# A change to a kernel

A Trainium2 kernel in raw Bass. Each change is traced through the code before it is run; then its result is given, and at the end why.

## The inputs

From the reference program:

~~~python
D_MODEL = 2048
BATCH = 1
SEQ = 256
DEPTH = 1
N_HEADS = 16
QK_NOPE_DIM = 128
QK_ROPE_DIM = 64
QK_HEAD_DIM = QK_NOPE_DIM + QK_ROPE_DIM
V_HEAD_DIM = 128
Q_LORA_RANK = 512
KV_LORA_RANK = 512
ROPE_THETA = 10000.0
Q_BLOCK = 128
POOL_WINDOWS = (2, 4, 8, 16)
POOL_GROUPS = 4
POOL_GROUP_DIM = D_MODEL // 8
POOL_WIDTH = POOL_GROUPS * POOL_GROUP_DIM
N_BRANCHES = 2
D_FF = (8 * D_MODEL + 3 * 256 - 1) // (3 * 256) * 256
EPS = 1e-6
IN_SPLITS = (Q_LORA_RANK, KV_LORA_RANK, QK_ROPE_DIM, POOL_WIDTH, N_BRANCHES * D_MODEL)
D_IN = sum(IN_SPLITS)
CHUNK = 64
SB_HEADS = 8
SB_HEAD_DIM = 128
SB_WIDTH = SB_HEADS * SB_HEAD_DIM
SGU_GROUPS = 8
SGU_GROUP_DIM = 128
SGU_WIDTH = SGU_GROUPS * SGU_GROUP_DIM
SGU_LEN = 128
D_FF_2 = 4 * D_MODEL
IN_COLS = 3 * SB_WIDTH + 2 * SGU_WIDTH + 2 * D_MODEL
_drawn_inputs = setup_inputs
def setup_inputs(seed=0):
    out = dict(first_inputs(seed))
    for name, value in second_inputs(seed + 1).items():
        if name != "x":
            out[name + "_2"] = value
    return out
def setup_inputs(seed=0):
    import zlib
    import numpy as np
    out = dict(_drawn_inputs(seed))
    spreads = {}
    factors = {'attn_norm_g': 4.413,
     'b_gate': 8.0,
     'q_a_norm_g': 8.0,
     'kv_a_norm_g': 8.0,
     'q_norm_g': 8.0,
     'k_norm_g': 8.0,
     'pool_scale': 14.532,
     'ffn_norm_g': 12.816,
     'g_q_2': 200.0,
     'g_k_2': 200.0,
     'sgu_ln_g_2': 38.384,
     'sgu_ln_b_2': 200.0,
     'b_spatial_2': 31.616,
     'g_mix_2': 5.24,
     'g_ff_2': 8.0}
    for name, (base, spread) in spreads.items():
        noise = np.random.default_rng([zlib.crc32(name.encode()), seed]).standard_normal(out[name].shape)
        drawn = base * np.exp(spread * noise) if base else spread * noise
        out[name] = __import__('jax').numpy.asarray(drawn.astype(out[name].dtype))
    for name, factor in factors.items():
        out[name] = (out[name] * factor).astype(out[name].dtype)
    return out
~~~

## The kernel

This version passes the check below. Parts that the changes do not touch are left out, as marked.

~~~python
import numpy as np
import concourse.bass as bass
from concourse import mybir
F32 = mybir.dt.float32
F32R = mybir.dt.float32r
I32 = mybir.dt.int32
ALU = mybir.AluOpType
ACT = mybir.ActivationFunctionType
AX = mybir.AxisListType
P = 128
TOK = 2
S = TOK * P
D = 2048
KC = D // P
N = 512
# ... lines 16 to 24 left out
COL_POOL = COL_KR + ROPE
COL_GATE = COL_POOL + POOL
PAIRS = HEADS // 2
SM_SCALE = QK ** -0.5
# ... lines 29 to 38 left out
RAW = 4
SPLIT = 4
LEAD = 4
LO_CREDIT = 2 * RAW
# ... lines 43 to 48 stand in the diff
C_END = 944
TWO_PI = 2 * np.pi
PI_1 = 6.28125
PI_2 = float(np.float32(np.round((TWO_PI - PI_1) * 2 ** 21) / 2 ** 21))
# ... lines 53 to 79 left out
class At:
    def __init__(self, name, i=0):
        gran = panel = 0
        for stage, turns, panels in PLAN:
            sizes = [k // 2 for k, _ in panels]
            if stage == name:
                break
            gran += turns * sum(sizes)
            panel += turns * len(panels)
        self.i, self.panels = i, panels
        self.gran0, self.panel0 = gran, panel
        self.starts = [sum(sizes[:p]) for p in range(len(sizes) + 1)]
        self.per = self.starts[-1]
        assert turns == 1 or self.per % (2 * RAW) == 0
    def gran(self, p, k=0):
        return self.i * self.per + (self.gran0 + self.starts[p] + k)
    def slot(self, p, k=0):
        return (self.gran0 + self.starts[p] + k) % SPLIT
    def raw_slot(self, p, k=0):
        return (self.gran0 + self.starts[p] + k) // 2 % RAW
    def loads(self, p, k=0):
        gran = self.gran0 + self.starts[p] + k
        return self.i * (16 * self.per // (2 * RAW)) + 16 * (gran // (2 * RAW) + (gran < KR_END))
    def end(self, p):
        return self.gran(p, self.panels[p][0] // 2)
    def panel(self, p):
        return self.i * len(self.panels) + (self.panel0 + p)
    def pair(self, p):
        return (self.panel0 + p) % 2
def two_blocks(nc, x, positions, attn_norm_g, w_in, b_gate, q_a_norm_g, w_q_b, kv_a_norm_g, w_kv_b,
# ... lines 110 to 113 left out
    at_byte = [(nc.sbuf_base + 31) // 32 * 32]
    def place(name, shape, dtype=F32, offset=None):
        size = 4 * int(np.prod(shape[1:]))
        if offset is None:
            offset = at_byte[0]
            at_byte[0] += (size + 31) // 32 * 32
        return nc.alloc_sbuf_tensor_at(name, shape, dtype, offset=offset)
    xres = place("xres", [P, TOK, D])
    lhs_hi = place("lhs_hi", [P, KC, S], F32R)
    lhs_lo = place("lhs_lo", [P, KC, S], F32R)
    raw = place("raw", [P, RAW, 4, N])
    w_hi = place("w_hi", [P, SPLIT, 2, N], F32R)
    w_lo = place("w_lo", [P, SPLIT, 2, N], F32R)
# ... lines 127 to 132 stand in the diff
    low_lo = place("low_lo", [P, 8, S], F32R)
    qk_t = place("qk_t", [P, 16, S], offset=low_at)
    con = place("con", [P, C_END])
    cols = place("cols", [P, 16])
    small = place("small", [P, 96])
    cosd = place("cosd", [P, TOK, ROPE])
    sind = place("sind", [P, TOK, ROPE])
    krr = place("krr", [P, TOK, ROPE])
    pos_i = place("pos_i", [P, TOK], I32)
    gain_t = place("gain_t", [P, KC])
# ... lines 143 to 148 stand in the diff
    def part(start, *shape):
        size = int(np.prod(shape))
        ap = arena[:, start:start + size]
        if len(shape) == 2:
            return ap.rearrange("p (a b) -> p a b", a=shape[0])
        if len(shape) == 3:
            return ap.rearrange("p (a b c) -> p a b c", a=shape[0], b=shape[1])
        return ap
# ... lines 157 to 182 left out
    squares = xres[:, 0, 0:TOK * 2 * QK].rearrange("p (t h d) -> p t h d", t=TOK, h=2)
    rope_a = part(4096, TOK, 2, ROPE)
    rope_b = part(4352, TOK, 2, ROPE)
    gain_q = part(5120, QK)
    gain_k = part(5312, QK)
# ... lines 188 to 193 stand in the diff
    us_t = part(1024, 4, 4 * TOK, 32)
    low_x = [part(0, 4, 4 * TOK, 32), part(2048, 4, 4 * TOK, 32)]
    low_t = [part(1024, 4, 4 * TOK, 32), part(3072, 4, 4 * TOK, 32)]
    turn_x = [turn_in, part(2048, 4, 4 * TOK, 32)]
# ... lines 198 to 233 left out
    x_inv = small[:, 72:74]
# ... lines 235 to 241 left out
    pairs = [nc.alloc_psum_tensor(f"pair{i}", [P, TOK, N], F32) for i in range(2)]
    aux = nc.alloc_psum_tensor("aux", [P, 4, N], F32)
    third = aux[:, 2:4, :]
    tail_bank = [pairs[1][:, 0, :], pairs[1][:, 1, :], aux[:, 0, :]]
    sem = nc.alloc_semaphore
    raw_loaded = [sem(f"raw_loaded{r}") for r in range(RAW)]
    hi_ready = sem("hi_ready")
    lo_ready = sem("lo_ready")
    gran_used = sem("gran_used")
    evac_done = sem("evac_done")
# ... lines 252 to 265 left out
    sumsq = sem("sumsq")
# ... lines 267 to 270 left out
    lhs_ready = sem("lhs_ready")
# ... lines 272 to 309 left out
    act_ready = sem("act_ready")
    hid_ready = sem("hid_ready")
    row_flipped = sem("row_flipped")
    row_moved = [sem(f"row_moved{i}") for i in range(2)]
    half_moved = [sem(f"half_moved{i}") for i in range(2)]
    flipped = sem("flipped")
    moving = sem("moving")
# ... lines 317 to 322 stand in the diff
    ws_ready = sem("ws_ready")
    sgu_mm = sem("sgu_mm")
    keys_copied = sem("keys_copied")
# ... lines 326 to 335 left out
    a_ready = sem("a_ready")
    out_done = sem("out_done")
    tail_mm = sem("tail_mm")
# ... lines 339 to 344 stand in the diff
    with block:
        @block.sync
        def _(sp):
            def load(at, p, w, col, row0=0, groups=None, skipped=0):
                kch, n = at.panels[p]
                for g in range(kch // 4) if groups is None else groups:
                    k = 2 * g
                    sp.wait_ge(lo_ready, at.gran(p, k) + 2 - skipped)
                    rows = w[bass.ds(row0 + g * 4 * P, 4 * P), bass.ds(col, n)]
                    sp.dma_start(raw[:, at.raw_slot(p, k), :, 0:n],
                                 rows.rearrange("(c p) n -> p c n", p=P)
                                 ).then_inc(raw_loaded[at.raw_slot(p, k)], 16)
            def move_half(n):
                sp.wait_ge(row_flipped, n + 1)
                r, f, kq = BLOCKS[n - 2]
                sp.wait_ge(lhs_ready, 8 * f + 2 * kq + 2)
# ... lines 361 to 366 left out
            for b in range(4):
                blk = slice(b * N, (b + 1) * N)
                if b == 0:
                    sp.dma_start(xres[:, 0, blk], x[0, 0:P, blk]).then_inc(x_first, 16)
                    sp.dma_start(xres[:, 1, blk], x[0, P:S, blk]).then_inc(x_loaded[0], 16)
                else:
                    sp.dma_start(xres[:, :, blk], token_rows(x[0])[:, :, blk]).then_inc(x_loaded[b], 16)
                if b < 2:
                    rows = w1[b * 4 * P:(b + 1) * 4 * P, COL_POOL:COL_POOL + N].rearrange("(c p) n -> p c n", p=P)
                    sp.dma_start(raw[:, b, 0:2, :], rows[:, 0:2]).then_inc(raw_first[b], 16)
                    sp.dma_start(raw[:, b, 2:4, :], rows[:, 2:4]).then_inc(raw_loaded[b], 16)
# ... lines 378 to 380 left out
            sp.dma_start(kr_raw, w1[:, COL_KR:COL_KR + P].rearrange("(c p) n -> p c n", p=P)).then_inc(kr_loaded, 16)
# ... lines 382 to 386 left out
            def move_p(u):
                sp.wait_ge(p_flipped, u)
# ... lines 389 to 398 left out
            def move_qk(u):
                sp.wait_ge(qk_flipped, u)
# ... lines 401 to 422 left out
            sp.wait_ge(qk_done, 1)
            sp.wait_ge(av_done, PAIRS - 1)
            sp.dma_start(xres[:, 0, :], x[0, 0:P, :]).then_inc(x_again, 16)
            sp.dma_start(xres[:, 1, 0:1536], x[0, P:S, 0:1536]).then_inc(x_again, 16)
# ... lines 427 to 429 left out
            load(at, 1, w_out[0], N, groups=[0])
            move_half(3)
            load(at, 1, w_out[0], N, groups=[1, 2, 3])
            for p in range(2, 4):
                load(at, p, w_out[0], p * N)
            at = At("ffn_first")
            load(at, 0, w_ffn_gate[0], 0)
# ... lines 437 to 445 stand in the diff
                ffn_block(At("ffn", i), i)
            ffn_block(At("ffn_last"), NB1 - 2)
            for j in range(4):
                load(At("ffn_last"), 6 + j, w_ffn_down[0], j * N, (NB1 - 1) * N)
            starts = (0, SB, COL_VS, COL_U, 2 * SB)
            at = At("in2")
            load(at, 0, w2, 0, groups=[0])
            for b in range(4):
                load(at, (b + 1) // 4, w2, (b + 1) // 4 * N, groups=[(b + 1) % 4])
# ... lines 455 to 486 left out
            last = At("ffn2_last")
            for j in range(3):
                sp.wait_ge(evac_done, last.panel(5 + j) + 1 + EVAC_CREDIT)
                sp.dma_start(token_rows(out[0])[:, :, j * N:(j + 1) * N],
                             xres[:, :, j * N:(j + 1) * N]).then_inc(out_done, 16)
            for n, (t, c0, c1) in enumerate(TAIL):
                sp.wait_ge(tail_rows, n + 1)
# ... lines 494 to 496 left out
        def _(pool):
# ... lines 498 to 517 left out
            pool.wait_ge(lo_ready, At("in").gran(KR, KC // 2 - 1) + 1 + LO_CREDIT)
# ... lines 519 to 528 left out
            with pool.Fori(1, PAIRS) as u:
# ... lines 530 to 532 left out
                pool.sem_inc(moving, 1)
# ... lines 534 to 538 left out
                pool.sem_inc(moving, 1)
# ... lines 540 to 543 left out
            def move(b, first=False, src=turn_in, dst=turn_out):
                pool.wait_ge(flipped, b + 1)
                if not first:
                    pool.wait_ge(moved_taken, b)
                pool.sem_inc(moving, 1)
                for f in range(4):
                    for a in range(4):
                        pool.dma_start(dst[f * 32:(f + 1) * 32, a], src[a * 32:(a + 1) * 32, f]
                                       ).then_inc(moved, 16)
            def move_rows(n):
                pool.wait_ge(row_flipped, n + 1)
                if n >= 2:
                    r, f, kq = BLOCKS[n - 2]
                    pool.wait_ge(lhs_ready, 8 * f + 2 * kq + 2)
                for f in range(2 if HALVED[n] else 4):
# ... lines 559 to 575 stand in the diff
            to_all(ln_g, sgu_ln_g_2[0], "ln")
            to_all(ln_b, sgu_ln_b_2[0], "ln")
            pool.dma_start(ws_raw, w_spatial_2[0].rearrange("g i j -> i g j")).then_inc(loaded["ln"], 16)
            for b in range(T_QK, T_US):
                move(b)
            for b in range(T_US, T_US + 2):
                move(b, False, us_x, us_t)
# ... lines 583 to 589 left out
        def _(act):
            def hi(at, p, k0, k1, after_panel=None):
                for k in range(k0, k1):
                    width = at.panels[p][1] if after_panel is None else after_panel
                    act.wait_ge(raw_loaded[at.raw_slot(p, k)], at.loads(p, k))
                    act.wait_ge(gran_used, at.gran(p, k) + 1)
                    h = (at.gran0 + at.starts[p] + k) % 2
                    nc.scalar.activation(w_hi[:, at.slot(p, k), :, 0:width],
                                         raw[:, at.raw_slot(p, k), 2 * h:2 * h + 2, 0:width],
                                         ACT.Copy).then_inc(hi_ready, 1)
            def panel_done(at, p):
                act.wait_ge(gran_used, at.end(p) + SPLIT)
# ... lines 602 to 604 left out
            def squares_of(b, at=None, p=None):
                if at is not None:
                    act.wait_ge(evac_done, at.panel(p) + 1 + EVAC_CREDIT)
# ... lines 608 to 611 left out
                if b == 3:
                    act.sem_inc(sumsq, 1)
# ... lines 614 to 618 left out
            def first_half(b):
                act.wait_ge(raw_first[b], 16)
                act.wait_ge(gran_used, at.gran(0, 2 * b) + 1)
# ... lines 622 to 677 left out
            def low_squares(p):
                panel_done(at, p)
                for t in range(TOK):
                    nc.scalar.activation(junk, pairs[at.pair(p)][:, t, :], ACT.Square,
                                         scale=x_inv[:, t:t + 1], accum_out=cq_ss[:, t:t + 1])
# ... lines 683 to 756 left out
            def attend_c(u):
                act.wait_ge(max_ready, u)
                for h in range(2):
                    for t in range(TOK):
                        c = slice(0, P) if t == 0 else slice(P, 3 * P)
                        nc.scalar.activation(probs[:, h, c], probs[:, h, c], ACT.Exp,
                                             scale=SM_SCALE, bias=row_max[:, 2 * t + h:2 * t + h + 1],
# ... lines 764 to 836 left out
            at, nxt = At("out"), At("ffn_first")
# ... lines 838 to 844 left out
            def hid_turn(b, c0=0, first=0):
                act.wait_ge(moved, (b + first) * 256 + 256)
                nc.scalar.activation(hid_rows(low_hi, c0), turn_out.rearrange("p a n i -> p n a i"),
                                     ACT.Copy).then_inc(hid_hi_ready, 1)
            def gate_function(at, p, b, func, src):
                panel_done(at, p)
                act.wait_ge(hid_ready, b + 1)
# ... lines 852 to 857 stand in the diff
            x_norm(11)
# ... lines 859 to 882 stand in the diff
            squares_of(1, at, 7)
            hi(at, 6, 8, 10)
            moved_block(8, 0, at.gran(6) + SPLIT)
            squares_of(2, at, 8)
            hi(at, 6, 10, 12)
            moved_block(9, 1, at.gran(6) + SPLIT)
            squares_of(3, at, 9)
            hi(nxt, 0, 4, 6)
# ... lines 891 to 905 left out
            def qk_moved(b):
                act.wait_ge(moved, 256 * (T_QK + b + 1))
                nc.scalar.activation(hid_rows(qk_t, 4 * b), turn_out.rearrange("p a n i -> p n a i"),
                                     ACT.Copy).then_inc(moved_taken, 1)
# ... lines 910 to 912 left out
            for p in range(1, 10):
                panel_done(at, p - 1)
                src = pairs[at.pair(p - 1)]
                if p <= 4:
                    act.wait_ge(qk2_sq, 2 * p - 1)
                    for t in range(TOK):
                        nc.scalar.activation(qk_sq[:, t, :], src[:, t, :], ACT.Square,
                                             scale=x_inv[:, t:t + 1])
# ... lines 921 to 1036 left out
        def _(dve):
            v = nc.vector
            def lo(at, p, k0, k1, width=None):
                for k in range(k0, k1):
                    n = at.panels[p][1] if width is None else width
                    h = (at.gran0 + at.starts[p] + k) % 2
                    dve.wait_ge(hi_ready, at.gran(p, k) + 1)
                    v.tensor_tensor(w_lo[:, at.slot(p, k), :, 0:n],
                                    raw[:, at.raw_slot(p, k), 2 * h:2 * h + 2, 0:n],
                                    w_hi[:, at.slot(p, k), :, 0:n].bitcast(F32),
                                    ALU.subtract).then_inc(lo_ready, 1)
            def panel_done(at, p):
                dve.wait_ge(gran_used, at.end(p) + SPLIT)
# ... lines 1050 to 1414 left out
            def add_x(at, p, col, pair=None):
                panel_done(at, p)
                xs = xres[:, :, col:col + N]
                ps = pairs[at.pair(p) if pair is None else pair][:]
                v.tensor_tensor(xs, xs, ps, ALU.add)
                dve.drain().then_inc(evac_done, 1)
# ... lines 1421 to 1426 left out
            dve.sem_inc(evac_done, 2)
            dve.wait_ge(av_stored, PAIRS)
            refill(8, 3)
            dve.sem_inc(side_go, 1)
# ... lines 1431 to 1464 left out
            def hid_turn(b, c0=0):
                dve.wait_ge(hid_hi_ready, b + 1)
                v.tensor_tensor(hid_rows(low_lo, c0), turn_out.rearrange("p a n i -> p n a i"),
                                hid_rows(low_hi, c0).bitcast(F32), ALU.subtract).then_inc(moved_taken, 1)
            def flip(b, src, dst=turn_in):
                if b is not None:
                    dve.wait_ge(moved, b * 256)
# ... lines 1472 to 1477 stand in the diff
                    v.scalar_tensor_tensor(hid[:, t, :], pairs[at.pair(p)][:, t, :], x_inv[:, t:t + 1],
                                           act_f[:, t, :], ALU.mult, ALU.mult)
                dve.drain().then_inc(evac_done, 1)
            def times_up(at, p, b):
                panel_done(at, p)
                for t in range(TOK):
                    v.scalar_tensor_tensor(hid[:, t, :], pairs[at.pair(p)][:, t, :], x_inv[:, t:t + 1],
                                           hid[:, t, :], ALU.mult, ALU.mult)
                dve.drain().then_inc(evac_done, 1)
                dve.sem_inc(hid_ready, 1)
                flip(b, by_chunk(hid))
            dve.drain()
            dve.sem_inc(side_go, 1)
            at = At("ffn_first")
            lo(at, 1, 0, 4)
# ... lines 1493 to 1522 stand in the diff
                gained(j)
                flip_rows(8 + j)
                lo(at, 6 + j, 5, 6)
            moved_block(28, 10, 2)
            lo(nxt, 0, 4, 7)
            moved_block(28, 11, 3)
            lo(nxt, 0, 7, 8)
            dve.sem_inc(qk2_sq, 1)
            at = At("in2")
            dve.drain()
            dve.sem_inc(side_go, 1)
# ... lines 1534 to 1536 left out
            def qk_norm(p):
# ... lines 1538 to 1546 left out
                rows = qk_rows.rearrange("p t (h d) -> p t h d", h=4)
# ... lines 1548 to 1550 left out
                dve.drain().then_inc(evac_done, 1)
# ... lines 1552 to 1555 left out
            def panel_taken(n):
                dve.wait_ge(gelu_done, n)
                dve.sem_inc(evac_done, 1)
# ... lines 1559 to 1674 left out
            def relu_square(at, b, src):
# ... lines 1676 to 1680 left out
                dve.sem_inc(hid_ready, 1)
# ... lines 1682 to 1709 left out
        def _(pe):
            def granule(at, p, k, left, c0, ps, start=True, stop=True, low_part=None):
# ... lines 1712 to 1714 left out
                parts = [(c, t, c0 + 2 * k + c, slice(t * P, (t + 1) * P)) for c in range(2) for t in range(TOK)]
                pe.wait_ge(hi_ready, at.gran(p, k) + 1)
# ... lines 1717 to 1719 left out
                if low_part is not None:
                    pe.wait_ge(lhs_ready, low_part)
                for c, t, ch, tok in parts:
                    nc.tensor.matmul(ps[:, t, 0:n], lo_t[:, ch, tok], w_hi[:, s, c, 0:n], start=False, stop=False)
                pe.wait_ge(lo_ready, at.gran(p, k) + 1 + LO_CREDIT)
                for c, t, ch, tok in parts:
                    mm = nc.tensor.matmul(ps[:, t, 0:n], hi_t[:, ch, tok], w_lo[:, s, c, 0:n], start=False,
                                          stop=stop and 2 * k + c == kch - 1)
# ... lines 1728 to 1738 stand in the diff
                    granule(at, p, 2 * g + 1, left, c0, ps, start, stop)
            wide, low = (lhs_hi, lhs_lo), (low_hi, low_lo)
            def turn(dst, src):
                return nc.tensor.transpose(dst, src, ident[0:src.shape[0], :])
            def gemm_after(at, f, n_hi):
                bank_free(at, 0)
# ... lines 1745 to 1771 left out
            def first_granule(k):
                s = at.slot(0, k)
                ps = pairs[at.pair(0)]
                parts = [(c, t, 2 * k + c, slice(t * P, (t + 1) * P)) for t in range(TOK) for c in range(2)]
                pe.wait_ge(hi_ready, at.gran(0, k) + 1)
# ... lines 1777 to 1780 left out
                for c, t, ch, tok in parts:
                    if c == 0:
                        pe.wait_ge(lhs_ready, k // 2 * 2 + t + 1)
                    nc.tensor.matmul(ps[:, t, :], lhs_lo[:, ch, tok], w_hi[:, s, c, :], start=False, stop=False)
                pe.wait_ge(lo_ready, at.gran(0, k) + 1 + LO_CREDIT)
                for c, t, ch, tok in parts:
                    mm = nc.tensor.matmul(ps[:, t, :], lhs_hi[:, ch, tok], w_lo[:, s, c, :], start=False,
# ... lines 1788 to 1799 left out
            for k in range(KC // 2):
                pe.wait_ge(lo_ready, at.gran(2, k) + 1 + LO_CREDIT)
                s = at.slot(2, k)
                for c in range(2):
                    ch = 2 * k + c
                    nc.tensor.matmul(dst, w_hi[:, s, c, 0:P], lhs_hi[:, ch, :], start=ch == 0, stop=False)
                    nc.tensor.matmul(dst, w_lo[:, s, c, 0:P], lhs_hi[:, ch, :], start=False, stop=False)
                    mm = nc.tensor.matmul(dst, w_hi[:, s, c, 0:P], lhs_lo[:, ch, :], start=False,
# ... lines 1808 to 1819 left out
            for j in range(8):
                dst = aux[:, j // 2, (j % 2) * S:(j % 2 + 1) * S]
                g, d = j // 2, j % 2
                for c in range(2):
                    mm = nc.tensor.matmul(dst, w_grp[:, g, c, d * P:(d + 1) * P], act_t[:, 2 * g + c, :],
# ... lines 1825 to 1844 left out
            def score(u, last=False):
                pe.wait_ge(qk_copied, u)
                parts = [(h, t, slice(t * P, (2 * t + 1) * P)) for h in range(2) for t in range(TOK)]
# ... lines 1848 to 1856 left out
                for h, t, c in parts:
                    mm = nc.tensor.matmul(aux[:, h, c], (last_q_rope if last else q_rope)[:, t * P:(t + 1) * P],
# ... lines 1859 to 1866 left out
            def last_values():
                pe.wait_ge(p_copied, 1)
                vr = v_rows[1]
                for h in range(2):
                    dst = aux[:, 0, h * S:(h + 1) * S]
                    nc.tensor.matmul(dst, vr[:, 0, h, :], p_t[:, h, 0:S], start=True, stop=False)
                    mm = nc.tensor.matmul(dst[:, P:S], vr[:, 1, h, :], p_t[:, h, S:S + P],
                                          start=False, stop=True)
                mm.then_inc(av_done, 1)
            def values(u, odd):
# ... lines 1877 to 1879 left out
                for h in range(2):
# ... lines 1881 to 1884 left out
                    mm = nc.tensor.matmul(dst[:, P:S].rearrange("p (a i) -> p a i", a=4), vr[:, 1, h, :],
# ... lines 1886 to 1906 left out
            pe.wait_ge(lhs_ready, 10)
            gemm(at, 0, wide, groups=[0], stop=False)
            pe.wait_ge(lhs_ready, 12)
            gemm(at, 0, wide, groups=[1], stop=False)
            values(PAIRS - 1, 0)
            pe.wait_ge(lhs_ready, 14)
# ... lines 1913 to 1925 left out
            pe.wait_ge(lhs_ready, 16)
            for p in range(2):
                gemm(at, 2 + p, wide, KC - 4, start=False)
            gemm(at, 4, wide)
            gemm(at, 5, wide)
            at = At("out")
            gemm_after(at, 2, 12)
            for p in range(1, 4):
                gemm(at, p, wide)
# ... lines 1935 to 1953 stand in the diff
                pe.wait_ge(ln_done, 1)
                for g in range(GROUPS):
                    mm = nc.tensor.matmul(aux[:, g // 2, (g % 2) * S:(g % 2 + 1) * S].rearrange("p (t d) -> p t d", t=TOK),
                                          ws_t[:, g, :], vs[:, :, g * P:(g + 1) * P], start=True, stop=True)
                    if g % 2:
                        mm.then_inc(sgu_mm, 1)
            for p in range(1, 10):
                gemm(at, p, wide, groups=[0])
# ... lines 1962 to 1990 left out
            for g in range(2):
                pe.wait_ge(lhs_ready, 8 * 5 + 2 * g + 2)
                gemm(at, 0, wide, 0, [g])
            for g in range(2):
                pe.wait_ge(lhs_ready, 8 * 5 + 2 * g + 6)
# ... lines 1996 to 2022 left out
            for n, (t, c0, c1) in enumerate(TAIL):
                tok, cs = slice(t * P, (t + 1) * P), slice(c0 - 3 * N, c1 - 3 * N)
                for ch in range(4):
                    s, c = at.slot(8, ch // 2), ch % 2
                    ps = tail_bank[n][:, 0:c1 - c0]
                    nc.tensor.matmul(ps, low_hi[:, 4 + ch, tok], w_hi[:, s, c, cs], start=ch == 0, stop=False)
                    nc.tensor.matmul(ps, low_hi[:, 4 + ch, tok], w_lo[:, s, c, cs], start=False, stop=False)
                    mm = nc.tensor.matmul(ps, low_lo[:, 4 + ch, tok], w_hi[:, s, c, cs], start=False, stop=ch == 3)
# ... lines 2031 to 2063 left out
~~~

## The check

Each version is built for the chip and then run in the instruction-level simulator with its race detector on. The run must end, and the outputs must be finite and agree with the reference within bounds. A version can fail by a data race, a semaphore race, a deadlock, NaN or inf, wrong values, a read of memory that it has not written, or a refusal by the build. The simulator fills memory that was never written with NaN and refuses most reads of bytes that still belong to an earlier tile. The race detector takes semaphore waits and drains, with what follows from them, as order. Queue order serves between TensorE's matmuls and transposes, except in the row-tile case below; on another engine it does not order a compute instruction's write after an earlier compute instruction's read, whatever the distance. It also counts as data races, when nothing orders them, two engines on one PSUM bank and 32-partition quadrant, reads included; two matmuls from different row tiles of one tiling mode into one bank and quadrant; and two Pool instructions in which different Q7 cores both read or both write the same 16 partitions, the cores being counted from each operand's start partition. A wait on an engine's compute instruction covers its earlier compute instructions. Most reads of SBUF or PSUM bytes last written under another tensor's name are refused, padding included.

## Change 1, to the kernel above

~~~diff
--- before.py
+++ after.py
@@ -43,6 +43,10 @@
 EVAC_CREDIT = 2
 NB1 = D_FF // N
 NB2 = D_FF2 // N
+SEVEN = (1, 3, 5, 7)
+T1, T3, T2, T4 = range(4)
+S1, S2, S3, S4 = range(4)
+B12, B21, B22 = 1, 2, 3
 TAIL = [(0, 3 * N, 4 * N), (1, 3 * N, 3 * N + 256), (1, 3 * N + 256, 4 * N)]
 T_QK, T_WS, T_US, T_FF2 = NB1, NB1 + 4, NB1 + 5, 7
 C_ID, C_CAUSAL, C_AFTER, C_ONES, C_PAST, C_FREQ, C_COUNT = 0, 128, 512, 640, 768, 896, 928
@@ -127,6 +131,7 @@
     mix_at = at_byte[0]
     mix = place("mix", [P, TOK, 2 * D])
     tri = place("tri", [P, 2 * P], F32R, mix_at + 4 * (2 * TOK * D - 2 * P))
+    act_at = at_byte[0]
     act_t = place("act_t", [P, KC, S])
     low_at = at_byte[0]
     low_hi = place("low_hi", [P, 8, S], F32R)
@@ -143,6 +148,15 @@
     k_rope = place("k_rope", [P, 2, S])
     arena_at = at_byte[0]
     arena = place("arena", [P, 6144])
+    s_hi = place("s_hi", [P, 4, 4, P], F32R, mix_at)
+    s_lo = place("s_lo", [P, 4, 4, P], F32R, mix_at + 4 * 2048)
+    s_sum = place("s_sum", [P, 4, 4, P], F32, mix_at + 4 * 4096)
+    x_pairs = place("x_pairs", [P, 4, 2, S], F32, mix_at + 4 * 6144)
+    t_hi = place("t_hi", [P, 4, N], F32R, mix_at + 4 * 4096)
+    t_at = [mix_at + 4 * 6144, act_at]
+    t_lo = [place(f"t_lo{b}", [P, 4, N], F32R, t_at[b]) for b in range(2)]
+    t_sum = [place(f"t_sum{b}", [P, 4, N], F32, t_at[b]) for b in range(2)]
+    sums = place("sums", [P, 2, TOK, N], F32, act_at + 4 * 2048)
     z_hi = place("z_hi", [P, 384], F32R, arena_at + 4 * 2048)
     z_lo = place("z_lo", [P, 384], F32R, arena_at + 4 * 2432)
     assert at_byte[0] <= nc.sbuf_base + nc.sbuf_bytes_remaining, at_byte[0]
@@ -188,6 +202,8 @@
     bias = part(5504, N)
     act_f = part(2048, TOK, N)
     hid = part(3072, TOK, N)
+    gates = part(0, TOK, N)
+    first_product = part(1024, N)
     turn_in = part(4096, 4, 4 * TOK, 32)
     turn_out = part(5120, 4, 4 * TOK, 32)
     us_x = part(0, 4, 4 * TOK, 32)
@@ -317,6 +333,19 @@
     moved = sem("moved")
     hid_hi_ready = sem("hid_hi_ready")
     moved_taken = sem("moved_taken")
+    up_loaded = [sem(f"up_loaded{r}") for r in range(RAW)]
+    s_sums_ready = sem("s_sums_ready")
+    s_hi_ready = sem("s_hi_ready")
+    s_ready = sem("s_ready")
+    t_sum_ready = sem("t_sum_ready")
+    t_hi_ready = sem("t_hi_ready")
+    t_lo_ready = sem("t_lo_ready")
+    t_used = sem("t_used")
+    products = sem("products")
+    product_copied = sem("product_copied")
+    gates_ready = sem("gates_ready")
+    sums_copied = sem("sums_copied")
+    sums_added = [sem(f"sums_added{j}") for j in range(4)]
     qk2_sq = sem("qk2_sq")
     gelu_done = sem("gelu_done")
     ln_done = sem("ln_done")
@@ -339,6 +368,14 @@
     tail_rows = sem("tail_rows")
     def hid_rows(low, c0):
         return low[:, c0:c0 + 4, :].rearrange("p c (t a i) -> p (c t) a i", t=TOK, a=4)
+    def unit(u):
+        return u // 4, 2 * (u % 4)
+    def up_loads(i, u):
+        return i * 32 + (u // 4 * 16 + 16)
+    def sevens(i, u):
+        return i * len(SEVEN) + SEVEN.index(u)
+    def two_slots(ring, at, p, k):
+        return ring[:, at.slot(p, k):at.slot(p, k) + 2].rearrange("p s c n -> p (s c) n")
     def token_rows(ap):
         return ap.rearrange("(t p) n -> p t n", p=P)
     block = nc.Block()
@@ -437,9 +474,17 @@
             load(at, 1, w_ffn_up[0], 0, groups=[0])
             move_half(7)
             load(at, 1, w_ffn_up[0], 0, groups=[1, 2, 3])
+            def load_unit(at, u, col):
+                p, k = unit(u)
+                r = at.raw_slot(p, k)
+                slot = raw[:, r].rearrange("p (c w) n -> p c w n", w=2)
+                sp.wait_ge(lo_ready, at.gran(p, k) + 2)
+                for w, wide_w, signal in ((0, w_ffn_gate[0], raw_loaded[r]), (1, w_ffn_up[0], up_loaded[r])):
+                    rows = wide_w[2 * u * P:(2 * u + 2) * P, bass.ds(col, N)]
+                    sp.dma_start(slot[:, :, w, :], rows.rearrange("(c p) n -> p c n", p=P)).then_inc(signal, 16)
             def ffn_block(at, i):
-                load(at, 0, w_ffn_gate[0], i * N + N)
-                load(at, 1, w_ffn_up[0], i * N + N)
+                for u in range(8):
+                    load_unit(at, u, i * N + N)
                 for j in range(4):
                     load(at, 2 + j, w_ffn_down[0], j * N, i * N)
             with sp.Fori(0, NB1 - 2) as i:
@@ -559,17 +604,58 @@
                     for a in range(4):
                         pool.dma_start(turn_t[n % 2][f * 32:(f + 1) * 32, a],
                                        turn_x[n % 2][a * 32:(a + 1) * 32, f]).then_inc(row_moved[n % 2], 16)
+            def add_sums(j, b):
+                pool.wait_ge(sums_copied, b * 4 + (j + 1))
+                if not isinstance(b, int) or b > 0:
+                    pool.wait_ge(sums_added[j], b * 16)
+                pool.sem_inc(moving, 1)
+                pool.dma_start(xres[:, :, j * N:(j + 1) * N], sums[:, j % 2], accum_op=ALU.add
+                               ).then_inc(sums_added[j], 16)
+            def s_forms():
+                g = nc.gpsimd
+                pool.wait_ge(lhs_ready, 32)
+                pool.wait_ge(sumsq, 4)
+                for q in range(4):
+                    c = slice(4 * q + 2, 4 * q + 4)
+                    g.tensor_tensor(x_pairs[:, q], lhs_hi[:, c, :].bitcast(F32), lhs_lo[:, c, :].bitcast(F32), ALU.add)
+                pool.drain()
+                a11, a21 = x_pairs[:, :, 0, 0:P], x_pairs[:, :, 0, P:S]
+                a12, a22 = x_pairs[:, :, 1, 0:P], x_pairs[:, :, 1, P:S]
+                g.tensor_tensor(s_sum[:, S1], a21, a22, ALU.add)
+                g.tensor_tensor(s_sum[:, S3], a21, a11, ALU.subtract)
+                pool.drain()
+                g.tensor_tensor(s_sum[:, S2], s_sum[:, S1], a11, ALU.subtract)
+                pool.drain()
+                g.tensor_tensor(s_sum[:, S4], a12, s_sum[:, S2], ALU.subtract)
+                pool.drain().then_inc(s_sums_ready, 1)
+                pool.wait_ge(s_hi_ready, 1)
+                for f in range(4):
+                    g.tensor_tensor(s_lo[:, f], s_sum[:, f], s_hi[:, f].bitcast(F32), ALU.subtract)
+                pool.drain().then_inc(s_ready, 1)
             pool.wait_ge(side_go, 1)
             to_all(gain, ffn_norm_g[0], "gain")
             for n in range(8):
                 move_rows(n)
             pool.wait_ge(side_go, 2)
+            s_forms()
+            move(0, True)
+            def block_sums(b):
+                add_sums(0, b)
+                add_sums(1, b)
+                move(b + 1)
+                add_sums(2, b)
+                add_sums(3, b)
+            block_sums(0)
+            with pool.Fori(1, NB1 - 2) as b:
+                block_sums(b)
+            add_sums(0, NB1 - 2)
+            add_sums(1, NB1 - 2)
+            move(NB1 - 1)
             to_all(gain, g_mix_2[0], "gain")
             to_all(gain_qk[:, 0:SB], g_q_2[0].rearrange("h d -> (h d)"), "qk2")
             to_all(gain_qk[:, SB:2 * SB], g_k_2[0].rearrange("h d -> (h d)"), "qk2")
-            move(0, True)
-            with pool.Fori(1, NB1) as b:
-                move(b)
+            add_sums(2, NB1 - 2)
+            add_sums(3, NB1 - 2)
             for n in range(8, 12):
                 move_rows(n)
             pool.wait_ge(side_go, 3)
@@ -852,6 +938,61 @@
                 for t in range(TOK):
                     nc.scalar.activation(act_f[:, t, :], src[:, t, :], func, scale=x_inv[:, t:t + 1])
                 act.drain().then_inc(act_ready, 1)
+            def hi_ordinary(at, u, i):
+                p, k = unit(u)
+                act.wait_ge(up_loaded[at.raw_slot(p, k)], up_loads(i, u))
+                hi(at, p, k, k + 2)
+            def hi_seven(at, u, i):
+                p, k = unit(u)
+                r = at.raw_slot(p, k)
+                act.wait_ge(raw_loaded[r], at.loads(p, k))
+                act.wait_ge(up_loaded[r], up_loads(i, u))
+                act.wait_ge(gran_used, at.gran(p, k) + 2)
+                nc.scalar.activation(two_slots(w_hi, at, p, k)[:, 1:4], raw[:, r, 1:4], ACT.Copy
+                                     ).then_inc(hi_ready, 2)
+            def hi_sums(u, i):
+                b = SEVEN.index(u) % 2
+                act.wait_ge(t_used, sevens(i, u) + 2)
+                for h in range(2):
+                    act.wait_ge(t_sum_ready, sevens(i, u) * 2 + (h + 1))
+                    nc.scalar.activation(t_hi[:, 2 * h:2 * h + 2], t_sum[b][:, 2 * h:2 * h + 2], ACT.Copy
+                                         ).then_inc(t_hi_ready, 1)
+            def copy_sums(at, j, i, first=False):
+                panel_done(at, 2 + j)
+                if j >= 2:
+                    act.wait_ge(sums_added[j - 2], i * 16 + 16)
+                elif not first:
+                    act.wait_ge(sums_added[j + 2], i * 16)
+                nc.scalar.activation(sums[:, j % 2], pairs[at.pair(2 + j)][:], ACT.Copy).then_inc(sums_copied, 1)
+            def unit_pairs(at, i):
+                for u in (2, 4, 6):
+                    hi_ordinary(at, u, i)
+                    hi_seven(at, u + 1, i)
+                    hi_sums(u + 1, i)
+                    if u == 2:
+                        hid_turn(i)
+            def block_sigmoids(at, i, first=False):
+                hi(at, 2, 0, 2)
+                act.wait_ge(products, i * 4 + 1)
+                nc.scalar.activation(first_product, aux[:, 0, :], ACT.Copy).then_inc(product_copied, 1)
+                hi(at, 3, 0, 2)
+                act.wait_ge(gates_ready, i + 1)
+                for t in range(TOK):
+                    nc.scalar.activation(act_f[:, t, :], gates[:, 1 - t, :], ACT.Sigmoid, scale=x_inv[:, t:t + 1])
+                act.drain().then_inc(act_ready, 1)
+                hi(at, 4, 0, 2)
+                copy_sums(at, 0, i, first)
+                hi(at, 5, 0, 2)
+                copy_sums(at, 1, i, first)
+            def block(at, i, first=False):
+                unit_pairs(at, i)
+                block_sigmoids(at, i, first)
+                nxt = At("ffn", i + 1)
+                hi_ordinary(nxt, 0, i + 1)
+                copy_sums(at, 2, i)
+                hi_seven(nxt, 1, i + 1)
+                copy_sums(at, 3, i)
+                hi_sums(1, i + 1)
             act.sem_inc(hid_ready, 1)
             at = At("ffn_first")
             hi(at, 1, 0, 4)
@@ -859,24 +1000,22 @@
             act.wait_ge(x_inv_ready, 2)
             gate_function(at, 0, 0, ACT.Sigmoid, pairs[at.pair(0)][:])
             hi(at, 1, 4, 8)
-            hi(at, 1, 8, 12)
-            def block(at, i, last=False):
-                hi(at, 0, 4, 8)
-                hi(at, 1, 0, 2)
-                hid_turn(i)
-                hi(at, 1, 2, 4)
-                gate_function(at, 0, i + 1, ACT.Sigmoid, pairs[at.pair(0)][:])
-                hi(at, 1, 4, 8)
-                for j in range(4):
-                    hi(at, 2 + j, 0, 2)
-                hi(at, 5, 2, 4)
-                if last:
-                    hid_turn(NB1 - 1, 4)
-                hi(at, 5, 4, 6)
-            with act.Fori(0, NB1 - 2) as i:
+            act.wait_ge(s_sums_ready, 1)
+            nc.scalar.activation(s_hi[:], s_sum[:], ACT.Copy).then_inc(s_hi_ready, 1)
+            hi_ordinary(At("ffn", 0), 0, 0)
+            hi_seven(At("ffn", 0), 1, 0)
+            hi_sums(1, 0)
+            block(At("ffn", 0), 0, True)
+            with act.Fori(1, NB1 - 2) as i:
                 block(At("ffn", i), i)
             at, nxt = At("ffn_last"), At("in2")
-            block(at, NB1 - 2, True)
+            unit_pairs(at, NB1 - 2)
+            block_sigmoids(at, NB1 - 2)
+            hi(at, 6, 0, 2)
+            copy_sums(at, 2, NB1 - 2)
+            hid_turn(NB1 - 1, 4)
+            hi(at, 7, 0, 2)
+            copy_sums(at, 3, NB1 - 2)
             hi(at, 6, 4, 6)
             squares_of(0, at, 6)
             hi(at, 6, 6, 8)
@@ -1472,6 +1611,69 @@
                 v.transpose(dst.rearrange("p f n i -> p n f i"), src).then_inc(flipped, 1)
             def by_chunk(rows):
                 return rows.rearrange("p t (c d) -> p c t d", c=4)
+            def lo_ordinary(at, u):
+                p, k = unit(u)
+                lo(at, p, k, k + 2)
+            def sums_seven(at, u, i):
+                p, k = unit(u)
+                r = at.raw_slot(p, k)
+                t = t_sum[SEVEN.index(u) % 2]
+                dve.wait_ge(raw_loaded[r], at.loads(p, k))
+                dve.wait_ge(up_loaded[r], up_loads(i, u))
+                dve.wait_ge(t_used, sevens(i, u) + 1)
+                v.tensor_tensor(t[:, T1:T3 + 1], raw[:, r, 0].unsqueeze(1).broadcast_to([P, 2, N]),
+                                raw[:, r, B12:B21 + 1], ALU.subtract)
+                dve.drain().then_inc(t_sum_ready, 1)
+                v.tensor_tensor(t[:, T2], raw[:, r, B21], t[:, T1], ALU.subtract)
+                dve.drain()
+                v.tensor_tensor(t[:, T4], raw[:, r, B22], t[:, T2], ALU.subtract)
+                dve.drain().then_inc(t_sum_ready, 1)
+            def lo_seven(at, u, i):
+                p, k = unit(u)
+                b = SEVEN.index(u) % 2
+                dve.wait_ge(hi_ready, at.gran(p, k) + 2)
+                v.tensor_tensor(two_slots(w_lo, at, p, k)[:, 1:4], raw[:, at.raw_slot(p, k), 1:4],
+                                two_slots(w_hi, at, p, k)[:, 1:4].bitcast(F32), ALU.subtract
+                                ).then_inc(lo_ready, 2)
+                for h in range(2):
+                    dve.wait_ge(t_hi_ready, sevens(i, u) * 2 + (h + 1))
+                    v.tensor_tensor(t_lo[b][:, 2 * h:2 * h + 2], t_sum[b][:, 2 * h:2 * h + 2],
+                                    t_hi[:, 2 * h:2 * h + 2].bitcast(F32), ALU.subtract).then_inc(t_lo_ready, 1)
+            def unit_pair(at, u, i):
+                lo_ordinary(at, u)
+                sums_seven(at, u + 1, i)
+                lo_seven(at, u + 1, i)
+            def recombine(at, i):
+                q0, q1 = pairs[at.pair(0)], pairs[at.pair(1)]
+                dve.wait_ge(product_copied, i + 1)
+                dve.wait_ge(products, i * 4 + 2)
+                v.tensor_tensor(hid, q0[:], first_product.unsqueeze(1).broadcast_to([P, 2, N]), ALU.add)
+                dve.drain().then_inc(evac_done, 1)
+                dve.wait_ge(products, i * 4 + 3)
+                v.tensor_tensor(gates, q1[:], hid[:, 1].unsqueeze(1).broadcast_to([P, 2, N]), ALU.add)
+                dve.drain()
+                dve.wait_ge(products, i * 4 + 4)
+                v.tensor_tensor(hid[:, 1], aux[:, 2, :], gates[:, 0], ALU.add)
+                v.tensor_tensor(gates[:, 1], aux[:, 3, :], gates[:, 1], ALU.add)
+                dve.drain()
+                v.tensor_tensor(gates[:, 0], q1[:, 1, :], gates[:, 0], ALU.add)
+                dve.drain().then_inc(evac_done, 1)
+                v.tensor_tensor(gates[:, 0], aux[:, 1, :], gates[:, 0], ALU.add)
+                dve.drain().then_inc(evac_done, 4)
+                dve.sem_inc(gates_ready, 1)
+            def gate_rows(b):
+                dve.wait_ge(act_ready, b + 1)
+                for t in range(TOK):
+                    v.scalar_tensor_tensor(act_f[:, t, :], gates[:, 1 - t, :], x_inv[:, t:t + 1],
+                                           act_f[:, t, :], ALU.mult, ALU.mult)
+                dve.drain()
+            def up_rows(b):
+                for t in range(TOK):
+                    v.scalar_tensor_tensor(hid[:, t, :], hid[:, t, :], x_inv[:, t:t + 1],
+                                           act_f[:, t, :], ALU.mult, ALU.mult)
+                dve.drain()
+                dve.sem_inc(hid_ready, 1)
+                flip(b, by_chunk(hid))
             def silu_gate(at, p, b):
                 dve.wait_ge(act_ready, b + 1)
                 for t in range(TOK):
@@ -1493,30 +1695,37 @@
             x_norm(3, 11)
             silu_gate(at, 0, 0)
             lo(at, 1, 4, 8)
-            lo(at, 1, 8, 12)
+            lo_ordinary(At("ffn", 0), 0)
             times_up(at, 1, None)
+            dve.wait_ge(s_ready, 1)
+            sums_seven(At("ffn", 0), 1, 0)
+            lo_seven(At("ffn", 0), 1, 0)
             def block(at, i, last=False):
-                lo(at, 0, 4, 8)
-                lo(at, 1, 0, 2)
+                unit_pair(at, 2, i)
                 hid_turn(i)
-                lo(at, 1, 2, 4)
-                silu_gate(at, 0, i + 1)
-                lo(at, 1, 4, 8)
+                unit_pair(at, 4, i)
+                unit_pair(at, 6, i)
                 lo(at, 2, 0, 2)
+                recombine(at, i)
                 lo(at, 3, 0, 2)
-                times_up(at, 1, i + 1)
-                for j in range(4):
-                    lo(at, 2 + j, 4, 6)
-                    if last and j == 2:
-                        hid_turn(NB1 - 1, 4)
-                    add_x(at, 2 + j, j * N)
+                gate_rows(i + 1)
+                lo(at, 4, 0, 2)
+                up_rows(i + 1)
+                lo(at, 5, 0, 2)
+                if not last:
+                    nxt = At("ffn", i + 1)
+                    unit_pair(nxt, 0, i + 1)
             with dve.Fori(0, NB1 - 2) as i:
                 block(At("ffn", i), i)
             at, nxt = At("ffn_last"), At("in2")
             block(at, NB1 - 2, True)
+            lo(at, 6, 0, 2)
+            hid_turn(NB1 - 1, 4)
+            lo(at, 7, 0, 2)
             dve.wait_ge(loaded["gain"], 32)
             for j in range(4):
                 lo(at, 6 + j, 4, 5)
+                dve.wait_ge(sums_added[j], 16 * (NB1 - 1))
                 add_x(at, 6 + j, j * N)
                 if j >= 2:
                     moved_block(28, 6 + j, j - 2)
@@ -1728,11 +1937,13 @@
                 mm.then_inc(gran_used, 1)
             def bank_free(at, p):
                 pe.wait_ge(evac_done, at.panel(p) - 1 + EVAC_CREDIT)
-            def gemm(at, p, left, c0=0, groups=None, ps=None, start=True, stop=True):
+            def gemm(at, p, left, c0=0, groups=None, ps=None, start=True, stop=True, free=None):
                 ps = pairs[at.pair(p)] if ps is None else ps
                 kch = at.panels[p][0]
                 groups = range(kch // 4) if groups is None else groups
-                if groups[0] == 0:
+                if free is not None:
+                    pe.wait_ge(*free)
+                elif groups[0] == 0:
                     bank_free(at, p)
                 for g in groups:
                     granule(at, p, 2 * g, left, c0, ps, start, stop)
@@ -1935,19 +2146,93 @@
             at = At("ffn_first")
             gemm_after(at, 3, 20)
             gemm(at, 1, wide)
-            def block(at, i, last=False):
-                gemm(at, 0, wide)
-                gemm(at, 1, wide)
+            def ordinary(at, u):
+                p, k0 = unit(u)
+                q0 = pairs[at.pair(0)]
+                bank = {(0, 0): aux[:, 3, :], (0, 1): q0[:, 0, :], (1, 0): aux[:, 1, :], (1, 1): aux[:, 2, :]}
+                for c in range(2):
+                    k, ch = k0 + c, 2 * u + c
+                    s = at.slot(p, k)
+                    parts = [(t, w, slice(t * P, (t + 1) * P)) for w in range(2) for t in range(TOK)]
+                    pe.wait_ge(hi_ready, at.gran(p, k) + 1)
+                    for t, w, tok in parts:
+                        nc.tensor.matmul(bank[t, w], lhs_hi[:, ch, tok], w_hi[:, s, w, :],
+                                         start=u == 0 and c == 0, stop=False)
+                    for t, w, tok in parts:
+                        nc.tensor.matmul(bank[t, w], lhs_lo[:, ch, tok], w_hi[:, s, w, :], start=False, stop=False)
+                    pe.wait_ge(lo_ready, at.gran(p, k) + 1 + LO_CREDIT)
+                    for t, w, tok in parts:
+                        mm = nc.tensor.matmul(bank[t, w], lhs_hi[:, ch, tok], w_lo[:, s, w, :], start=False,
+                                              stop=u == 6 and c == 1 and (t, w) == (1, 0))
+                    mm.then_inc(gran_used, 1)
+            def seven(at, u, i):
+                p, k = unit(u)
+                q0, q1 = pairs[at.pair(0)], pairs[at.pair(1)]
+                n = SEVEN.index(u)
+                b_hi, b_lo = two_slots(w_hi, at, p, k), two_slots(w_lo, at, p, k)
+                first, last, c = u == SEVEN[0], u == SEVEN[-1], 2 * u
+                def product(bank, s_pair, t_pair, fresh):
+                    for s, t, a, z in ((s_pair[0], t_pair[0], True, False), (s_pair[1], t_pair[0], False, False),
+                                       (s_pair[0], t_pair[1], False, True)):
+                        mm = nc.tensor.matmul(bank, s, t, start=fresh and first and a, stop=last and z)
+                    return mm
+                def tokens(t, ch):
+                    return lhs_hi[:, ch, t * P:(t + 1) * P], lhs_lo[:, ch, t * P:(t + 1) * P]
+                def form(f):
+                    return s_hi[:, f, n, :], s_lo[:, f, n, :]
+                def block_of(f):
+                    return b_hi[:, f, :], b_lo[:, f, :]
+                def sum_of(f):
+                    return t_hi[:, f, :], t_lo[n % 2][:, f, :]
+                pe.wait_ge(hi_ready, at.gran(p, k) + 2)
+                pe.wait_ge(lo_ready, at.gran(p, k) + 2 + LO_CREDIT)
+                mm = product(aux[:, 0, :], tokens(0, c), block_of(B12), True)
+                if last:
+                    mm.then_inc(products, 1)
+                product(q0[:, 0, :], tokens(0, c + 1), block_of(B22), False)
+                pe.wait_ge(t_lo_ready, sevens(i, u) * 2 + 2)
+                mm = product(q0[:, 1, :], form(S2), sum_of(T2), True)
+                if last:
+                    mm.then_inc(products, 1)
+                product(aux[:, 3, :], form(S4), block_of(B21), False).then_inc(gran_used, 2)
+                product(q1[:, 1, :], form(S1), sum_of(T1), True)
+                mm = product(q1[:, 0, :], form(S3), sum_of(T3), True)
+                if last:
+                    mm.then_inc(products, 1)
+                product(aux[:, 2, :], tokens(1, c + 1), sum_of(T4), False).then_inc(t_used, 1)
+                if last:
+                    pe.sem_inc(products, 1)
+            def copied(n):
+                return sums_copied, n
+            def block(at, i, first=False):
+                if first:
+                    bank_free(at, 0)
+                else:
+                    pe.wait_ge(sums_copied, i * 4 - 1)
+                    pe.wait_ge(evac_done, at.panel(0) + EVAC_CREDIT)
+                ordinary(at, 0)
+                if first:
+                    bank_free(at, 1)
+                    pe.wait_ge(s_ready, 1)
+                else:
+                    pe.wait_ge(sums_copied, i * 4)
+                for u in range(1, 8):
+                    if u in SEVEN:
+                        seven(at, u, i)
+                    else:
+                        ordinary(at, u)
                 pe.wait_ge(moved_taken, i + 1)
                 for j in range(4):
-                    gemm(at, 2 + j, low)
-            with pe.Fori(0, NB1 - 2) as i:
+                    gemm(at, 2 + j, low, free=None if j < 2 else copied(i * 4 + (j - 1)))
+            pe.sem_inc(t_used, 2)
+            block(At("ffn", 0), 0, True)
+            with pe.Fori(1, NB1 - 2) as i:
                 block(At("ffn", i), i)
             at = At("ffn_last")
-            block(at, NB1 - 2, True)
+            block(at, NB1 - 2)
             pe.wait_ge(moved_taken, NB1)
             for j in range(4):
-                gemm(at, 6 + j, low, 4)
+                gemm(at, 6 + j, low, 4, free=copied(4 * (NB1 - 2) + 3 + j) if j < 2 else None)
             at = At("in2")
             gemm_after(at, 4, 28)
             def spatial():
~~~

### Trace

1. Hunks in order.
   - Constants for the odd units and the T/S indices.
   - Overlays: `s_hi`, `s_lo`, `s_sum`, `x_pairs`, `t_hi`, `t_lo0`/`t_sum0` on `mix`; `t_lo1`/`t_sum1`, `sums` on `act_t`.
   - `gates` and `first_product` in the arena, new semaphores, index helpers.
   - SP: paired gate/up loads.
   - Pool: `s_forms`, accumulating DMAs into `xres`, later gain loads.
   - ACT: high parts, copies of products and panels, sigmoid.
   - DVE: T sums, low parts, `recombine`.
   - PE: `ordinary`, `seven`, and a `free` argument to `gemm`.

2. Is the algebra right? Raw rows are B11 (gate, c), B12 (up, c), B21 (gate, c+1), B22 (up, c+1). The code gives T1=B11-B12, T3=B11-B21, T2=B21-T1, T4=B22-T2, and S1=a21+a22, S3=a21-a11, S2=S1-a11, S4=a12-S2.
   - This is Winograd's form with the weight columns swapped; T4, S3 and T3 are negated consistently.
   - `hid[0]`=q0[0]+P1 is up for tokens 0. `hid[1]`=P1+P6.
   - `gates[0]`=that+P7 and `gates[1]`=that+P5.
   - aux2 completes up for tokens 1, aux3 completes gate for tokens 0, and P5 plus aux1 complete gate for tokens 1. The reads `gates[:, 1 - t, :]` match. The values agree.

3. Do the chunks agree? `ordinary` takes u=0,2,4,6, chunks 0,1;4,5;8,9;12,13. `seven` takes 2,3;6,7;10,11;14,15, and `x_pairs[:, q]` uses 4q+2 and 4q+3. Together that is all 16, once each.

4. Start flags. `ordinary(0)` opens aux1, aux2, aux3 and q0[0]. `seven(1)` opens aux0, q0[1], q1[1] and q1[0]. Each is its own 2 KiB bank, so no group clears another's bits, as the Trainium skill's PSUM page requires.

5. Load counts. A block holds 24 granules, twelve raw pairs, so u and u+4 share a slot. `up_loads` gives 16 and 32 for i=0, 48 and 64 for i=1. Each slot gets two up loads per block. The load wait `gran + 2` with credit 8 means that the pair eight granules back was subtracted. The DVE sums of that pair precede its `lo_ready` increment, so the raw bytes are free.

6. Split slots. An even granule pair starts at slot 0 or 2, so `two_slots` never wraps. `hi_seven` waits for gran+2, covering both slots. `gran_used` rises by 2 after the B21 product; the remaining products use only forms, tokens and T sums.

7. T buffers. PE grants `t_used`=2. DVE waits n+1, ACT waits n+2: n=0 needs 1 and 2, n=1 needs 2 and 3, n=4 (i=1,u=1) needs 5 and 6. The double-buffered sum waits for seven n-2 and the single `t_hi` waits for n-1. `t_lo` is written in place over `t_sum` half by half and PE reads only `t_lo`, so names agree.

8. Does `t_hi` overwrite live `s_sum`, or `t_sum0` live `x_pairs`? DVE waits `s_ready`, signalled after the Pool's final drain. ACT's `t_hi` write follows `t_sum_ready`. ACT's own read of `s_sum` precedes `s_hi_ready`, on which Pool waited. Both closed.

9. Bank reuse. `recombine` adds 1+1+4=6 to `evac_done`, equal to six panels. Panel 2 needs the first (q0 read), panel 3 the second (q1 read). Panel 4 waits `sums_copied` 4i+1, panel 5 4i+2. The next block waits 4(i+1)-1 before q0 and 4(i+1) before q1, and all six evacuations before aux. At the last block panels 6 and 7 wait 4(NB1-2)+3 and +4.

10. The `sums` ring. ACT's j=2 waits for `sums_added[0]` at 16i+16; j=0 of the next block waits `sums_added[2]` at 16(i+1). Pool issues adds 0 and 1, then the move, then 2 and 3. The move needs `flipped` b+2, made in `up_rows`, which needs nothing from copy 2. No cycle. DVE's final `add_x` waits 16*(NB1-1), matching b=0 to NB1-2. Each accumulate waits for its predecessor on the same columns.

11. ACT order: `hi(at, 4)` needs panel 2 used, which needs the first evacuation, after `product_copied`; ACT sends that before. `hi_ordinary(nxt, 0)` needs panel 4 used, which needs copy 0, already issued. `hi_seven(nxt, 1)` needs panel 5, hence copy 1, also issued. In the last block `hi(6)` and `hi(7)` match DVE's `lo` order around `hid_turn`.

12. Arena. `gates` and `first_product` take 0 to 1535. The gain load now follows `move(NB1 - 1)`, which waits `flipped` after the last `recombine`. The definitions of `gain` and `gain_qk` are left out. `hid` is rewritten only after drains following its transpose. ACT's next `act_f` and `first_product` writes follow `gates_ready`.

13. `pool.wait_ge(sumsq, 4)`: the lines that count `sumsq` are mostly left out; no printed line contradicts 4.

14. `products`. The first three increments ride on matmuls; the fourth is `pe.sem_inc(products, 1)` directly after the aux2 product, with no drain. Could DVE read aux2 or q1 too soon? The Trainium skill's PSUM page warns that a sequencer-only increment may fire while a matmul is in flight. On that reading wait 3 could be met early and aux2 read before its last write. The check, however, states that a wait on an engine's compute instruction covers its earlier compute instructions, and if `sem_inc` counts as such an instruction the fourth value covers the aux2 product. This stays the weakest place.

15. Operands: each DVE instruction in `recombine` takes one PSUM input; Pool touches only SBUF; the accumulating DMA is on Pool, as the skill's DMA page demands.

16. Weighing: counts, banks and algebra all close. The riskiest access is DVE's read of `aux[:, 2, :]`, closed by `products` at 4i+4 provided that the PE increment covers the earlier matmuls. If it does not, the failure would be a semaphore race on `products`, or the PSUM race behind it. The forecast is a pass, with that reservation.

Verdict before the run: it passes the check (chance of passing: 60 in 100).

### Result

The version failed with a semaphore race.

~~~text
SemaphoreRace: Activation (I-2989) waits for semaphore $202 products >= 1, which can be met by PE (I-10419) (incremented it to 1) and also by PE (I-10439) (incremented it to 4): on hardware the wait may pass after either.
~~~

## Trying a fix

Step 14 found it: PE's I-10439 is the bare `pe.sem_inc(products, 1)`, unordered after the matmul increment I-10419, so either can meet the Activation wait I-2989 for 1. The fourth signal must come from a matmul; `t_used`, already on the aux2 product, supplies it at 4i+6.

~~~diff
--- before.py
+++ after.py
@@ -974,5 +974,5 @@
             def block_sigmoids(at, i, first=False):
                 hi(at, 2, 0, 2)
-                act.wait_ge(products, i * 4 + 1)
+                act.wait_ge(products, i * 3 + 1)
                 nc.scalar.activation(first_product, aux[:, 0, :], ACT.Copy).then_inc(product_copied, 1)
                 hi(at, 3, 0, 2)
@@ -1647,11 +1647,11 @@
                 q0, q1 = pairs[at.pair(0)], pairs[at.pair(1)]
                 dve.wait_ge(product_copied, i + 1)
-                dve.wait_ge(products, i * 4 + 2)
+                dve.wait_ge(products, i * 3 + 2)
                 v.tensor_tensor(hid, q0[:], first_product.unsqueeze(1).broadcast_to([P, 2, N]), ALU.add)
                 dve.drain().then_inc(evac_done, 1)
-                dve.wait_ge(products, i * 4 + 3)
+                dve.wait_ge(products, i * 3 + 3)
                 v.tensor_tensor(gates, q1[:], hid[:, 1].unsqueeze(1).broadcast_to([P, 2, N]), ALU.add)
                 dve.drain()
-                dve.wait_ge(products, i * 4 + 4)
+                dve.wait_ge(t_used, sevens(i, SEVEN[-1]) + 3)
                 v.tensor_tensor(hid[:, 1], aux[:, 2, :], gates[:, 0], ALU.add)
                 v.tensor_tensor(gates[:, 1], aux[:, 3, :], gates[:, 1], ALU.add)
@@ -2201,6 +2201,4 @@
                     mm.then_inc(products, 1)
                 product(aux[:, 2, :], tokens(1, c + 1), sum_of(T4), False).then_inc(t_used, 1)
-                if last:
-                    pe.sem_inc(products, 1)
             def copied(n):
                 return sums_copied, n
~~~

All increments of `products` now ride on matmuls, three a block, so each wait has one ordered source. `t_used` starts at 2 and gains four a block, reaching 4i+6 at the last aux2 product, which also covers the earlier writes of aux1 and aux3. The new count can be reached before `recombine` releases anything, so no cycle arises. The remaining risk is a fault hidden behind the first, such as the `sumsq` count. Chance of passing: 77 in 100.

The patched version passed the check.

The run confirms that the three matmul increments of `products` and the `t_used` gate at 4i+6 leave no race that the check sees; the patched version was not run on a chip. The patch cures the fault, since every increment of `products`, and the increment of `t_used` to 4i+6, now marks a completed matmul. The bare `pe.sem_inc(t_used, 2)` stays, but it comes before all of these matmuls and reports none of them. The last wait of `recombine` still stands for the end of the same aux2 product that the `sem_inc` followed. The try said that the fourth signal must come from a matmul; that is too strict, since an increment on a PE drain in place of the bare one was another possible repair, which was not tried.

## Why change 1 failed

The Trainium skill's PSUM page decides the case: a sequencer-only increment waits only for earlier instructions to be dispatched, not completed. ACT's copy of `aux[:, 0, :]` could therefore start before that bank's last product.

Before the change, a panel's readers waited in `panel_done` on `gran_used`, which PE raises with `mm.then_inc(gran_used, 1)`, on the matmul itself. A chip is exposed to the bare increment too, by the same page: early reads or a PSUM collision are possible. No chip run shows it.

The trace in hindsight. Step 14 reached the right line, `pe.sem_inc(products, 1)`, and cited the right rule. It then closed the point with "a wait on an engine's compute instruction covers its earlier compute instructions", under the unchecked condition that `sem_inc` counts as such an instruction. The cited page answers that: an increment on a sequencer instruction, with neither a drain nor a wait before it that orders it after the matmul's completion, is no completion signal, while one on the matmul or on a drain is. Step 16 built the pass on the same condition.

Step 14 also looked mainly at the waits for 3 and 4. An increment that can overtake the other three meets the first wait as well, which is what the message reports.

The printed code showed the contrast: in `recombine`, `dve.sem_inc(gates_ready, 1)` follows `dve.drain().then_inc(evac_done, 4)`, while PE has no drain before its own.

Steps 5 and 9 hold: `sums_seven` runs before `lo_seven`, and the sum for `evac_done` is 1+1+4.

To carry over. When a change adds a bare `sem_inc` after an engine's instructions, with neither a drain nor a wait that orders it after their completion, treat it as able to overtake their increments of the same semaphore. Test every wait on that semaphore against it, the lowest value first: the wait is safe if the bare increment is ordered after the wait itself or after the increments that it counts.
